# A change to a kernel

A Trainium2 kernel in raw Bass. Each change is traced through the code before it is run; then its result is given, and at the end why.

## The inputs

From the reference program:

~~~python
D_MODEL = 1024
BATCH = 1
SEQ = 256
DEPTH = 2
DEC_BATCH = 8
DEC_SEQ = 8
PAST_LEN = 1024
PAGE_SIZE = 128
BRANCH_W = 512
N_BRANCH = 4
A_HEADS = 4
A_DK = 128
A_DV = 128
B_HEADS = 8
B_Q_RANK = 384
B_KV_RANK = 256
B_NOPE = 64
B_ROPE = 32
B_VDIM = 64
C_CH = 512
C_WIDTH = 31
D_HEADS = 4
D_DK = 128
D_DV = 128
FFN_HIDDEN = -(-8 * D_MODEL // (3 * 256)) * 256
CHUNK = 128
Q_BLOCK = 128
ROPE_BASE = 10000.0
LN_EPS = 1e-5
RMS_EPS = 1e-6
DEEPNORM_ALPHA = (2 * DEPTH) ** 0.25
DEEPNORM_BETA = (8 * DEPTH) ** -0.25
CACHE_W = B_KV_RANK + B_ROPE
IN_SIZES = (A_HEADS * A_DK, A_HEADS * A_DK, A_HEADS * A_DV, A_HEADS * A_DV, A_HEADS, A_HEADS,
            B_Q_RANK, B_KV_RANK, B_ROPE,
            2 * C_CH,
            D_HEADS * D_DK, D_HEADS * D_DK, D_HEADS * D_DV, D_HEADS * D_DV,
            N_BRANCH * D_MODEL)
IN_OFFSETS = tuple(int(o) for o in np.cumsum(IN_SIZES)[:-1])
N_IN = int(sum(IN_SIZES))
A_F_OFFSET = IN_OFFSETS[4]
~~~

The reference program's inputs, by name, type and shape:

~~~text
x_prompt: float32 [1, 256, 1024]
x_sample: float32 [8, 8, 1024]
cache_mla: float32 [2, 80, 128, 288]
state_mlstm_C: float32 [2, 8, 4, 128, 128]
state_mlstm_n: float32 [2, 8, 4, 128]
state_mlstm_m: float32 [2, 8, 4]
state_conv: float32 [2, 8, 30, 512]
state_ret: float32 [2, 8, 4, 128, 128]
page_table: int32 [8, 8]
c_prompt: float32 [1, 1024]
c_sample: float32 [8, 1024]
w_ada: float32 [2, 1024, 6144]
b_ada: float32 [2, 6144]
w_in: float32 [2, 1024, 9896]
b_in: float32 [2, 9896]
mla_q_norm: float32 [2, 384]
mla_w_uq: float32 [2, 384, 768]
mla_kv_norm: float32 [2, 256]
mla_w_uk: float32 [2, 256, 8, 64]
mla_w_uv: float32 [2, 256, 8, 64]
conv_w: float32 [2, 31, 512]
conv_b: float32 [2, 512]
conv_ln_g: float32 [2, 512]
conv_ln_b: float32 [2, 512]
w_branch: float32 [2, 4, 512, 1024]
w_out: float32 [2, 1024, 1024]
ln1_g: float32 [2, 1024]
ln1_b: float32 [2, 1024]
w_ffn1: float32 [2, 1024, 2816]
w_ffn3: float32 [2, 1024, 2816]
w_ffn2: float32 [2, 2816, 1024]
ln2_g: float32 [2, 1024]
ln2_b: float32 [2, 1024]
~~~

## The kernel

This version passes the check below. Parts that the changes do not touch are left out, as marked.

~~~python
from contextlib import ExitStack
import numpy as np
import concourse.bass as bass
from concourse import mybir
from concourse.alu_op_type import AluOpType as ALU
F32 = mybir.dt.float32
F32R = mybir.dt.float32r
I32 = mybir.dt.int32
ACT = mybir.ActivationFunctionType
AX = mybir.AxisListType.X
P = 128
D_MODEL, SEQ, DEPTH, NB, TS, PAST, PAGE = 1024, 256, 2, 8, 8, 1024, 128
NS = NB * TS
T = SEQ + NS
KC = D_MODEL // P
H = 4
# ... lines 17 to 20 left out
FT = HID // P
# ... lines 22 to 24 left out
LN_EPS, RMS_EPS = 1e-5, 1e-6
QSCALE = P ** -0.5
BSCALE = (NOPE + ROPE) ** -0.5
NEG = -1.0e30
TOK = [(0, 128), (128, 128), (256, NS)]
W = 129
SAMP = slice(SEQ, T)
# ... lines 32 to 64 left out
BLOCKS += [("out", i) for i in range(4)] + FFN[:1] + [("ada", 20)] + FFN[1:2] + [("ada", 23)] + FFN[2:] + STAGED
# ... lines 66 to 72 stand in the diff
    for _b in BLOCKS[8:] if _l else BLOCKS:
        if (_l, _b) in ORDER or _b in STAGED:
            continue
        ORDER.append((_l, _b))
# ... lines 77 to 83 stand in the diff
TILES = (["small", "kv0", "kv1", "bq0", "bq1", "bq2"] + [f"{x}{i}" for x in ("aq", "ak", "av", "ao", "ca", "cg", "dq", "dk", "dv", "dg") for i in range(4)]
         + [f"g{n}_{i}" for n in range(4) for i in range(8)])
BIAS = {n: 48 + i for i, n in enumerate(TILES)}
SM = {}
# ... lines 88 to 91 left out
NSM = _at
# ... lines 93 to 153 left out
    c["eps"] = np.tile(np.array([[LN_EPS, RMS_EPS, 1.0, 0.0]], f), (P, 1))
# ... lines 155 to 167 left out
        self.waited, self.last = {}, {}
        self.layer = 0
    def sem(self, name):
        if name not in self.sems:
            self.sems[name] = self.ctx.enter_context(self.nc.semaphore(name))
        return self.sems[name]
    def ev(self, name, label, by=1, layer=None):
        key = name, self.layer if layer is None else layer, label
        self.total[name] = self.total.get(name, 0) + by
        assert key not in self.value, key
        self.value[key] = self.total[name]
        self.last[name.split("_")[0]] = (name, self.total[name])
        return self.sem(name), by
    def at(self, name, label, layer=None):
        return self.sem(name), self.known[name, self.layer if layer is None else layer, label] if self.known else 1
    def times(self, name, each, layer=None):
        return self.sem(name), each * ((self.layer if layer is None else layer) + 1)
def decoder_program(nc, a, known):
    ctx = ExitStack()
    with ctx:
        place = {}
# ... lines 189 to 193 left out
        C = Counts(nc, ctx, known)
        ev, at, times = C.ev, C.at, C.times
# ... lines 196 to 201 left out
        def cs(name):
            o, n = CAT[name]
            return const[:, o:o + n]
        ident, gather = cs("ident"), cs("gather")
        ones = cs("causal")[:, P:2 * P]
        smallw = sb("smallw", [P, NSM])
        def sw(name, i=0, n=1):
            o = (SM[name] if name in SM else BIAS[name]) + i
            return smallw[:, o:o + n]
        x = sb("x", [P, KC, T])
        u = sb("u", [P, KC, T])
        acc = sb("acc", [P, KC, T])
        ring = sb("ring", [P, RING, 2048])
# ... lines 215 to 217 left out
        mod = sb("mod", [P, 48, 9])
# ... lines 219 to 226 left out
        gt = sb("gt", [P, 4, T])
        tmp = sb("tmp", [P, 2, T])
        std = sb("std", [P, T])
        stats = sb("stats", [P, 128])
        pages = sb("pages", [1, NB * NPG], I32)
        wh = sb("wh", [P, 2, 1024], F32R)
# ... lines 233 to 245 left out
        vtok = part(3 * H * W, dict(n=3, h=H, d=W), "n h d")
# ... lines 247 to 251 left out
        qz = part(2 * 544, None, None)
        hh0 = used[0] - 2 * 512 - 2 * 544 - 3 * 512
        grow = part(6 * T, dict(r=6, t=T), "r t", start=hh0)[0:4]
        r4 = part(T, None, None, start=hh0 + 6 * T)
# ... lines 256 to 269 left out
        uhi, ulo = over("uhi", [P, KC, T], "u"), over("ulo", [P, KC, T], "x")
        wlx = over("wlx", [P, RING, 2048], "ring")
# ... lines 272 to 277 stand in the diff
        vlat = accf[:, 0:1024].rearrange("p (n f) -> p n f", n=2)
# ... lines 279 to 295 left out
        taps_ps = ctx.enter_context(nc.psum_tensor("taps_ps", [P, 512], F32))
# ... lines 297 to 301 left out
        def landed(eng, block, layer=None):
# ... lines 303 to 312 left out
        with nc.Block() as block:
            block_end = {}
            @block.tensor
            def _(pe):
# ... lines 317 to 331 left out
                def last_use(g, sem, name, layer=None):
                    block_end[g] = (sem, name, C.layer if layer is None else layer)
                for C.layer in range(DEPTH):
# ... lines 335 to 340 left out
                    def halves_tile(o, hi, q, n, name):
                        def low(k):
                            return nc.tensor.matmul(o, wlx[:, n % RING, k * P:(k + 1) * P], uhi[:, k, :], start=False, stop=False)
                        for first in (0, KC // 2):
                            half = range(first, first + KC // 2)
# ... lines 346 to 357 left out
                            if not first:
                                pe.wait_ge(*at("dve_u", "low"))
                                for k in half:
# ... lines 361 to 381 stand in the diff
                        low = wlx[:, n % RING, j * KC * P:(j + 1) * KC * P]
# ... lines 383 to 396 left out
                            nc.tensor.matmul(o, hi[:, k * P:(k + 1) * P], xl[:, k, :], start=False, stop=False).then_inc(*ev("pe_h", (q, j)))
                            nc.tensor.matmul(o, low[:, k * P:(k + 1) * P], xh[:, k, :], start=False, stop=True).then_inc(*ev("pe_z", name))
# ... lines 399 to 404 left out
                        for k in range(KC):
                            last = nc.tensor.matmul(o, low[:, k * P:(k + 1) * P], xh[:, k, :], start=False, stop=k == KC - 1)
                        last.then_inc(*ev("pe_z", name))
# ... lines 408 to 413 stand in the diff
                            else:
                                split_tile(q, n, j, name, free[j], uhi, ulo)
# ... lines 416 to 419 left out
                    def turn(p, layer=None):
                        layer = C.layer if layer is None else layer
                        turned[layer] = 2 * p + 2
                        pe.wait_ge(*at("act_mod", 2 * p + 1, layer))
                        ps = bank("m", ("adaT", p), ("dve_mod", ("sum", p)), layer)
                        for j in range(4):
                            last = nc.tensor.transpose(ps[:, j * P:(j + 1) * P], rowb[:, j // 2, j % 2 * P:(j % 2 + 1) * P], ident)
                        last.then_inc(*ev("pe_m", ("adaT", p), layer=layer))
                    def condition(i, layer):
                        if ("ada", i) in STAGED:
                            pe.wait_ge(*times("in_staged", 16 * len(STAGED), layer))
# ... lines 431 to 437 stand in the diff
                        last.then_inc(*ev("pe_z", ("ada", i), layer=layer))
                        if n is not None:
                            last_use(n, "pe_z", ("ada", i), layer)
                    def ada(a0, a1, through=True, layer=None):
                        layer = C.layer if layer is None else layer
                        for i in range(a0, a1):
                            condition(i, layer)
                            if i % 2 == 0 and turned[layer] < i:
                                turn(i // 2 - 1, layer)
                        if through:
                            turn(a1 // 2 - 1, layer)
# ... lines 449 to 456 left out
                    in_tiles(("small", "kv0"), [("dve_s", "kr"), ("act_b", ("sq", 0))], first=True)
# ... lines 458 to 620 left out
                            nc.tensor.transpose(ps[0:tn, 0:100], r4[0:100, t0:t0 + tn], ident[0:100, 0:100]).then_inc(*ev("pe_m", ("g4T", t)))
# ... lines 622 to 701 left out
                        nc.tensor.transpose(ps[0:NS, 0:NS], pb[0:NS, b % 2, 512:576], ident[0:NS, 0:NS]).then_inc(*ev("pe_m", ("snT", b)))
# ... lines 703 to 760 left out
                        def go():
                            if b >= 1:
                                sample_back(b - 1)
                            if b < NB:
                                sample_turn(b)
                            if b == CONV_NORM:
                                channel_sum("conv var", sqc, 4, ("act_cy", ("sq", 3)), ("act_cy", "std"))
                        return go
                    def at_the_end(b):
                        def go():
                            if b < NB:
                                sample_values(b)
                            else:
                                sample_out()
# ... lines 775 to 786 left out
                    def mean_part(which, k):
                        if k == 0:
                            bank("m", ("strips", which), ("act_n", ("strips", which)))
                        pe.wait_ge(*at("dve_r", ("r", which, k)))
                        g = 32 * (k % 4)
                        return nc.tensor.matmul(banks[C.layer, ("strips", which)][g:g + 32, 0:T], ones[:, 0:32], u[:, k, :], start=k < 4, stop=k >= 4)
                    def norm_mean(which, meanwhile=None):
                        for k in range(KC // 2, KC):
                            last = mean_part(which, k)
                        last.then_inc(*ev("pe_m", ("strips", which)))
                        if meanwhile:
# ... lines 798 to 814 stand in the diff
# ... lines 815 to 907 left out
                    def last_sums():
                        pe.wait_ge(*at("act_n", ("sqs", 2)))
                        ps = bank("m", ("var", 2), ("dve_r", ("xn", 2, KC - 1)))
                        nc.tensor.matmul(ps[:, 0:T], gather, std[:], start=True, stop=False)
                        pe.wait_ge(*at("dve_r", ("mu", 2, KC - 1)))
                        group("m", ("rest", 2), ("dve_r", ("mu all", 2)), [(ones, u[:, KC - 1, :])])
# ... lines 914 to 920 stand in the diff
                                pe.wait_ge(*at("dve_f", j))
                            if i % 16 == 0:
                                hi, lo = ffn_weights(FT + i // 16)
# ... lines 924 to 930 stand in the diff
                            elif i % 16 == 15:
                                last.then_inc(*ev("pe_z", ("ffn2", i // 16)))
# ... lines 933 to 946 stand in the diff
                    layer = C.layer if layer is None else layer
                    return a[name][(slice(layer, layer + 1),) + tuple(slice(None) for _ in range(len(a[name].shape) - 1))]
# ... lines 949 to 964 left out
                def load_small(layer):
                    sp.dma_start(smallw[:, 0:SM["ln2g"]], of(dram("small", layer), "p f")[:, 0:SM["ln2g"]]).then_inc(C.sem("in_small"), 16)
                def load_last_norm(layer):
                    sp.dma_start(smallw[:, SM["ln2g"]:], of(dram("small", layer), "p f")[:, SM["ln2g"]:]).then_inc(C.sem("in_ln2"), 16)
# ... lines 969 to 975 stand in the diff
# ... lines 976 to 1058 left out
                        sp.dma_start(x[:], a["o_y"] if C.layer else a["x"]).then_inc(C.sem("in_x"), 16)
# ... lines 1060 to 1067 left out
            def _(act):
                for C.layer in range(DEPTH):
                    def go(sem, label, out, in_, func, **kw):
                        in_turn(act, "act")
                        return nc.scalar.activation(out, in_, func, **kw).then_inc(*ev(sem, label))
# ... lines 1073 to 1075 left out
                    def m(name):
                        act.wait_ge(*at("pe_m", name))
                        return banks[C.layer, name]
# ... lines 1079 to 1088 left out
                    def high(q, halves=(0, 1), layer=None):
# ... lines 1090 to 1106 left out
                    if C.layer == 0:
                        act.wait_ge(pre["pre_c"], 16)
                        nc.scalar.activation(siluc[:, :, 0:9], mod[:, 0:KC, :], ACT.Silu).then_inc(pre["pre_act"], 1)
# ... lines 1110 to 1116 stand in the diff
                                if n // 4 == first // 4:
                                    act.wait_ge(*at("pe_z", ("ada", i)))
# ... lines 1119 to 1127 left out
                            for k in range(first, first + KC // 2):
                                prompt_high(k)
                                if k == first:
                                    act.wait_ge(*at("dve_u", ("s2", first)))
                                    go("act_uh", ("samples", first), uhi[:, first:first + KC // 2, SAMP], samples[:, first:first + KC // 2, :], ACT.Copy)
                        high(0, (1,))
# ... lines 1134 to 1143 stand in the diff
                    for i, name in enumerate(("kv0", "kv1", "bq0", "bq1", "bq2")):
# ... lines 1145 to 1147 left out
                        go("act_b", ("z", i), ckv[:, i, :] if i < 2 else bqz[:, i - 2, :], ps[:, 0:T], ACT.Identity, bias=sw(name))
                        go("act_b", ("sq", i), sq5[:, i, :], ps[:, 0:T], ACT.Square, bias=sw(name))
# ... lines 1150 to 1155 stand in the diff
                    for r in range(2):
                        go("act_q", ("qr", r), qr[:, r, :], z(("uq", 4 + r))[:, 0:T], ACT.Copy)
# ... lines 1158 to 1167 left out
                    def prompt_exp(h):
                        for i in range(2):
                            act.wait_ge(*at("dve_pa", ("nm", h, i)))
                            go("act_pa", ("e", h, i), pp[:, i, 0:(i + 1) * P], pp[:, i, 0:(i + 1) * P], ACT.Exp,
                               bias=stats[:, 4 + i:5 + i], scale=BSCALE, accum_out=stats[:, 8 + i:9 + i])
# ... lines 1173 to 1378 left out
                    def squares(which):
                        for k in range(KC):
                            act.wait_ge(*at("dve_r", ("mu", which, k)))
                            nc.scalar.activation(acc[:, k, :], u[:, k, :], ACT.Square).then_inc(*ev("act_n", ("sq", which, k)))
                        go("act_n", ("std", which), std[:], m(("var", which))[:, 0:T], ACT.Sqrt, bias=cs("eps")[:, 0:1], scale=1.0 / D_MODEL)
# ... lines 1384 to 1452 left out
                            ada(a_, a_ + 1, C.layer + 1)
# ... lines 1454 to 1480 stand in the diff
                    def V():
                        in_turn(dve, "dve")
                        return nc.vector
# ... lines 1484 to 1486 left out
                    def m(name):
                        dve.wait_ge(*at("pe_m", name))
                        return banks[C.layer, name]
# ... lines 1490 to 1501 left out
                    def modulate_halves():
                        def per_batch(v):
                            return v[:, :, 1:9].rearrange("p k (b t) -> p k b t", t=1).to_broadcast([P, KC // 2, NB, TS])
                        samples = taps_ps[:, :].rearrange("p (k t) -> p k t", k=KC)
                        for first in (0, KC // 2):
# ... lines 1507 to 1512 left out
                            V().tensor_scalar_add(sc, sc, 1.0).then_inc(*ev("dve_u", ("sc", first)))
                            dve.wait_ge(*at("dve_u", ("sc", first)))
                            dve.wait_ge(pre["pre_x"], 16)
                            ds = samples[:, half, :].rearrange("p k (b t) -> p k b t", b=NB)
                            V().tensor_tensor(ds, x[:, half, SAMP].rearrange("p k (b t) -> p k b t", b=NB), per_batch(sc), ALU.mult).then_inc(*ev("dve_u", ("s1", first)))
                            dve.wait_ge(*at("dve_u", ("s1", first)))
                            V().tensor_tensor(ds, ds, per_batch(sh), ALU.add).then_inc(*ev("dve_u", ("s2", first)))
                            if first:
                                dve.wait_ge(*at("act_hq", (0, 0)))
                                V().tensor_tensor(low_ring(SPLIT[0])[:, 0:512], ring_of(SPLIT[0])[:, 0:512], wh[:, 0, 0:512], ALU.subtract).then_inc(*ev("dve_u", "low"))
# ... lines 1523 to 1525 left out
                                V().tensor_scalar(held[k], x[:, k, 0:SEQ], mod[:, KC + k, 0:1], mod[:, k, 0:1], ALU.mult, ALU.add).then_inc(*ev("dve_u", ("p", k)))
                            dve.wait_ge(*at("act_uh", ("samples", first)))
                            V().tensor_tensor(ulo[:, half, SAMP], samples[:, half, :], uhi[:, half, SAMP], ALU.subtract).then_inc(*ev("dve_ul", ("samples", first)))
                            for k in mine:
                                dve.wait_ge(*at("act_uh", k))
# ... lines 1531 to 1553 stand in the diff
                    if C.layer == 0:
                        nc.vector.memset(siluc[:, :, 9:32], 0.0).then_inc(pre["pre_dve"], 1)
# ... lines 1556 to 1563 stand in the diff
                    V().tensor_scalar_add(grow[:, 0, :], ps[0:4, 0:T], sw("small")[0:4]).then_inc(*ev("dve_s", "i"))
                    V().tensor_scalar_add(grow[:, 5, :], ps[32:36, 0:T], sw("small")[32:36]).then_inc(*ev("dve_s", "f"))
                    V().tensor_scalar_add(krz[64:96, :], ps[64:96, 0:T], sw("small")[64:96]).then_inc(*ev("dve_s", "kr"))
# ... lines 1567 to 1652 left out
                            V().tensor_tensor(pp[:, i, 0:n], m(("ps", h, i))[:, 0:n], cs("negP")[:, 256 - n:256], ALU.add).then_inc(*ev("dve_pa", ("s", h, i)))
# ... lines 1654 to 1969 left out
                    for k in range(KC):
                        gated(1, k // 4 * 4, k % 4)
# ... lines 1972 to 1977 stand in the diff
                        mean = m(("mean", 2))
                        V().scalar_tensor_tensor(out=u[:, d, :], in0=mean[:, 0:T], scalar=part, in1=u[:, d, :], op0=ALU.mult, op1=ALU.add
                                               ).then_inc(*ev("dve_r", "ax centred"))
# ... lines 1981 to 1986 stand in the diff
                                        ALU.mult).then_inc(*ev("dve_r", ("g", 2, d)))
# ... lines 1988 to 1990 left out
                        nc.vector.tensor_tensor(u[:, d, SAMP], ps[:, SAMP], u[:, d, SAMP], ALU.add).then_inc(*ev("dve_r", ("mu", 2, d)))
                    def variance_late():
                        dve.wait_ge(*at("act_n", "rest squared"))
                        V().scalar_tensor_tensor(out=tmp[:, 1, :], in0=m(("var", 2))[:, 0:T], scalar=1.0 / D_MODEL, in1=gt[:, 1, :], op0=ALU.mult,
                                               op1=ALU.subtract).then_inc(*ev("dve_r", ("var", 2)))
                        rest = m(("rest", 2))
# ... lines 1997 to 2006 left out
                            nc.vector.tensor_scalar_mul(x[:, half, :], x[:, half, :], ALPHA).then_inc(*ev("dve_r", ("ax", half.start)))
# ... lines 2008 to 2017 left out
                            nc.vector.tensor_tensor(u[:, d, SAMP], ps[:, SAMP], x[:, d, SAMP], ALU.add).then_inc(*ev("dve_r", ("r", 1, d)))
                    def residual(which, name, g, src_x, split=None):
                        for d in range(KC):
                            if split:
# ... lines 2022 to 2028 stand in the diff
                            dve.wait_ge(*at("dve_mod", 11 if which == 1 else 23))
                            nc.vector.tensor_scalar_mul(ps[:, 0:SEQ], ps[:, 0:SEQ], mod[:, g + d, 0:1]).then_inc(*ev("dve_r", ("gp", which, d)))
# ... lines 2031 to 2039 left out
                    def centre(which):
                        ps = m(("mean", which))
                        for k in range(KC):
                            nc.vector.scalar_tensor_tensor(out=u[:, k, :], in0=ps[:, 0:T], scalar=-1.0 / D_MODEL, in1=u[:, k, :], op0=ALU.mult,
                                                   op1=ALU.add).then_inc(*ev("dve_r", ("mu", which, k)))
                    def deviation(which):
                        dve.wait_ge(*at("act_n", ("std", which)))
                        V().reciprocal(banks[C.layer, ("var", which)][:, 0:T], std[:]).then_inc(*ev("dve_r", ("rs", which)))
                        dve.wait_ge(*at("dve_r", ("rs", which)))
                        return banks[C.layer, ("var", which)][:, 0:T]
# ... lines 2050 to 2053 left out
                    def nine(name):
                        return sw(name, 0, KC).rearrange("p (k c) -> p k c", c=1).to_broadcast([P, KC, 9])
# ... lines 2056 to 2060 left out
                    V().tensor_tensor(sh, sh, shifted, ALU.add).then_inc(*ev("dve_u2", "sh"))
# ... lines 2062 to 2092 left out
                        V().tensor_tensor(ps[:, 0:T], ps[:, 0:T], std[:], ALU.mult).then_inc(*ev("dve_r", ("fr", name)))
                        nc.vector.tensor_copy(own, ps[:, T:T + 9]).then_inc(*ev("dve_r", ("fb", name)))
# ... lines 2095 to 2099 left out
                            nc.vector.tensor_tensor(x[:, k, :], u[:, k, :], rstd, ALU.mult).then_inc(*ev("dve_r", ("xn", 1, k)))
# ... lines 2101 to 2120 left out
                    V().tensor_tensor(ds, xs, sc_, ALU.mult).then_inc(*ev("dve_u2", "s1"))
                    dve.wait_ge(*at("dve_u2", "s1"))
                    V().tensor_tensor(ds, ds, sh_, ALU.add).then_inc(*ev("dve_u2", "s2"))
# ... lines 2124 to 2137 left out
                    for j in range(FOLDED, FT):
# ... lines 2139 to 2144 left out
                        elif j <= FOLDED + KC:
                            k = j - FOLDED - 1
                            if k >= KC // 2:
                                dve.wait_ge(*at("pool_x", k))
# ... lines 2149 to 2165 stand in the diff
                    def G():
                        in_turn(pool, "pool")
                        return nc.gpsimd
                    def low(q, halves=(0, 1)):
                        for i in halves:
                            pool.wait_ge(*at("act_hq", (q, i)))
                            half = slice(i * 1024, (i + 1) * 1024)
# ... lines 2173 to 2201 stand in the diff
                    for name in ("kv1", "bq1", "ao0"):
# ... lines 2203 to 2277 left out
                    for q in range(FFN_BLOCKS):
# ... lines 2279 to 2287 left out
                        if q == FOLDED + 1:
                            pool.wait_ge(*at("act_x", "samples"))
                            for k in range(KC // 2, KC):
                                G().tensor_tensor(xlo[:, k, :], acc[:, k, :], xhi[:, k, :], ALU.subtract).then_inc(*ev("pool_xl", k))
# ... lines 2292 to 2300 stand in the diff
            end = first
# ... lines 2302 to 2322 left out
    small = np.zeros((L, P, NSM), f)
# ... lines 2324 to 2382 left out
def kernel(**inputs):
# ... lines 2384 to 2396 left out
    L = DEPTH
# ... lines 2398 to 2408 left out
~~~

## The check

Each version is built for the chip and then run in the instruction-level simulator with its race detector on. The run must end, and the outputs must be finite and agree with the reference within bounds. A version can fail by a data race, a semaphore race, a deadlock, NaN or inf, wrong values, a read of memory that it has not written, or a refusal by the build. The simulator fills memory that was never written with NaN and refuses most reads of bytes that still belong to an earlier tile.

## Change 1, to the kernel above

~~~diff
--- before.py
+++ after.py
@@ -66,7 +66,7 @@
 NBLK = len(BLOCKS)
 SPLIT = [b for b in BLOCKS if b[0] in ("in", "out")]
 RING = 3
-ADA_BEHIND = {2 + a: a for a in range(6)}
+ADA_BEHIND = {2 + a: a for a in range(8)}
 ORDER = []
 for _l in range(DEPTH):
     _more = _l < DEPTH - 1
@@ -77,7 +77,7 @@
         if _more and _b[0] == "ffn2" and _b[1] - 1 in ADA_BEHIND:
             ORDER.append((_l + 1, ("ada", ADA_BEHIND[_b[1] - 1])))
     if _more:
-        ORDER += [(_l + 1, ("ada", 6)), (_l + 1, ("in", "small", "kv0")), (_l + 1, ("ada", 7))]
+        ORDER += [(_l + 1, ("in", "small", "kv0"))]
 PLACE = {b: g for g, b in enumerate(ORDER)}
 assert len(ORDER) == DEPTH * (NBLK - len(STAGED)) == len(PLACE)
 ARENA = 16512
@@ -272,6 +272,7 @@
         ghi, glo = over("ghi", [P, KC, T], "arena"), over("glo", [P, KC, T], "arena", KC * T)
         hhi, hlo = over("hhi", [P, FT, T], "arena"), over("hlo", [P, FT, T], "arena", FT * T)
         folded0 = (FT + FOLDED) * T
+        normed2, x1 = (nc.alloc_sbuf_tensor_at(n_, [P, KC, T], F32, offset=place["y"] + 4 * o_) for n_, o_ in (("normed2", 4096), ("x1", 0)))
         chi, clo = over("chi", [P, KC, WF], "arena", folded0), over("clo", [P, KC, WF], "arena", folded0 + KC * WF)
         staged = {b: arena[:, o:o + 2048] for b, o in zip(STAGED, (2 * KC * T, folded0 + 2 * KC * WF))}
         accf = acc[:].rearrange("p k t -> p (k t)")
@@ -361,21 +362,34 @@
                                     low(k)
                         last.then_inc(*ev("pe_z", name))
                     def opening_tile(q, n, name, freed_by):
-                        o, hi = bank("z", name, freed_by)[:, 0:T], wh[:, 0, :]
                         pe.wait_ge(*at("act_hq", (q, 0)))
-                        if C.layer == 0:
-                            return halves_tile(o, hi, q, n, name)
-                        pe.wait_ge(*at("act_uh", "samples"))
-                        pe.wait_ge(*at("pool_l", (q, 0)))
+                        halves_tile(bank("z", name, freed_by)[:, 0:T], wh[:, 0, :], q, n, name)
+                    def opening_pair(q, n, names, free):
+                        out = [bank("z", name, f)[:, 0:T] for name, f in zip(names, free)]
+                        def high(j, k, values, start=False):
+                            return nc.tensor.matmul(out[j], wh[:, j, k * P:(k + 1) * P], values[:, k, :], start=start, stop=False)
+                        def low(j, k, stop=False):
+                            return nc.tensor.matmul(out[j], wlx[:, n % RING, (j * KC + k) * P:(j * KC + k + 1) * P], uhi[:, k, :], start=False, stop=stop)
+                        for j in range(2):
+                            pe.wait_ge(*at("act_hq", (q, j)))
+                            pe.wait_ge(*at("pool_l", (q, j)))
                         for k in range(KC):
+                            if k % (KC // 2) == 0:
+                                pe.wait_ge(*at("act_uh", ("samples", k)))
                             pe.wait_ge(*at("act_uh", k))
-                            nc.tensor.matmul(o, hi[:, k * P:(k + 1) * P], uhi[:, k, :], start=k == 0, stop=False)
-                            nc.tensor.matmul(o, wlx[:, n % RING, k * P:(k + 1) * P], uhi[:, k, :], start=False, stop=False)
-                        pe.wait_ge(*at("dve_ul", "samples"))
+                            for j in range(2):
+                                high(j, k, uhi, k == 0)
+                                if k < KC - 1:
+                                    low(j, k)
                         for k in range(KC):
+                            if k % (KC // 2) == 0:
+                                pe.wait_ge(*at("dve_ul", ("samples", k)))
                             pe.wait_ge(*at("dve_ul" if k < KC // 2 else "pool_ul", k))
-                            last = nc.tensor.matmul(o, hi[:, k * P:(k + 1) * P], ulo[:, k, :], start=False, stop=k == KC - 1)
-                        last.then_inc(*ev("pe_z", name))
+                            for j in range(2):
+                                last = high(j, k, ulo)
+                        last.then_inc(*ev("pe_h", (q, 1)))
+                        for j in range(2):
+                            low(j, KC - 1, True).then_inc(*ev("pe_z", names[j]))
                     def split_tile(q, n, j, name, freed_by, xh, xl, ready=None):
                         o, hi = bank("z", name, freed_by)[:, 0:T], wh[:, j, :]
                         pe.wait_ge(*at("act_hq", (q, j)))
@@ -408,6 +422,10 @@
                     def in_tiles(names, free, first=False, fill=(None, None)):
                         q = SPLIT.index(("in",) + names)
                         n, _ = weights(("in",) + names)
+                        if first and C.layer:
+                            opening_pair(q, n, names, free)
+                            last_use(n, "pe_z", names[1])
+                            return
                         for j, name in enumerate(names):
                             if first and j == 0:
                                 opening_tile(q, n, name, free[j])
@@ -431,7 +449,7 @@
                             n, w = None, staged["ada", i]
                         else:
                             n, w = weights(("ada", i), layer)
-                        ps = bank("m" if layer and i < 6 or i >= 22 else "z", ("ada", i), ("act_mod", i), layer)
+                        ps = bank("m" if layer and i < 8 or i >= 22 else "z", ("ada", i), ("act_mod", i), layer)
                         for k in range(KC):
                             g = 32 * (k % 4)
                             last = nc.tensor.matmul(ps[g:g + 32, 0:256], siluc[:, k, :], w[:, k * 256:(k + 1) * 256], start=k < 4, stop=k >= 4)
@@ -798,17 +816,6 @@
                             meanwhile()
                         pe.wait_ge(*at("act_n", ("strips", which)))
                         group("m", ("mean", which), ("dve_r", ("mu", which, KC - 1)), [(gather, std[:])])
-                    def norm_sums(which):
-                        norm_mean(which)
-                        if C.layer + 1 < DEPTH:
-                            ada(6, 7, through=False, layer=C.layer + 1)
-                        ps = bank("m", ("var", which), ("dve_r", ("xn", which, KC - 1)))
-                        for k in range(KC):
-                            pe.wait_ge(*at("act_n", ("sq", which, k)))
-                            last = nc.tensor.matmul(ps[:, 0:T], ones, acc[:, k, :], start=k == 0, stop=k == KC - 1)
-                        last.then_inc(*ev("pe_m", ("var", which)))
-                        if C.layer + 1 < DEPTH:
-                            ada(7, 8, layer=C.layer + 1)
                     for i in range(4):
                         n, w = weights(("out", i))
                         q = SPLIT.index(("out", i))
@@ -914,7 +921,7 @@
                         pe.wait_ge(*at("act_n", ("sq", 2, KC - 1)))
                         nc.tensor.matmul(ps[:, 0:T], ones, acc[:, KC - 1, :], start=False, stop=True).then_inc(*ev("pe_m", ("var", 2)))
                     for d in range(KC):
-                        ps = bank("z", ("fo", d), ("dve_r", ("r" if d < KC - 1 or C.layer < DEPTH - 1 else "mu", 2, d)))
+                        ps = bank("z", ("fo", d), ("dve_r", ("r" if d < KC - 1 else "mu", 2, d)))
                         for j in range(FT):
                             i = d * FT + j
                             if d == 0:
@@ -924,7 +931,7 @@
                             if i % 16 == 8:
                                 pe.wait_ge(*at("pool_w", FT + i // 16))
                             last = three(ps[:, 0:T], hi, lo, i % 16, hhi[:, j, :], hlo[:, j, :], j == 0, j == FT - 1)
-                            if d == KC - 1 and C.layer == DEPTH - 1:
+                            if d == KC - 1:
                                 early_sums(j)
                             if j == FT - 1:
                                 last.then_inc(*ev("pe_z", ("fo", d)))
@@ -933,14 +940,9 @@
                             if i % 16 == 15 and i // 16 in ADA_BEHIND and C.layer + 1 < DEPTH:
                                 a_ = ADA_BEHIND[i // 16]
                                 ada(a_, a_ + 1, through=False, layer=C.layer + 1)
-                            if i // 16 == 8 and i % 16 == 15 and C.layer + 1 < DEPTH:
-                                turn(2, C.layer + 1)
-                    if C.layer == DEPTH - 1:
-                        last_sums()
-                    else:
-                        for k in range(KC // 2):
-                            mean_part(2, k)
-                        norm_sums(2)
+                            if i == 168 and C.layer + 1 < DEPTH:
+                                turn(3, C.layer + 1)
+                    last_sums()
             @block.sync
             def _(sp):
                 def dram(name, layer=None):
@@ -969,7 +971,7 @@
                 def store_y(layer):
                     for k in (0, KC // 2):
                         sp.wait_ge(*at("act_n", ("x", 2, k + KC // 2 - 1), layer))
-                        sp.dma_start(a["o_y"][:, k:k + KC // 2, :], x[:, k:k + KC // 2, :]).then_inc(C.sem("out_y"), 16)
+                        sp.dma_start(a["o_y"][:, k:k + KC // 2, :], (x if layer == DEPTH - 1 else x1)[:, k:k + KC // 2, :]).then_inc(C.sem("out_y"), 16)
                 def load_pages(b):
                     r = b % 2
                     pgs = [sp.value_load(pages[0:1, b * NPG + g:b * NPG + g + 1], min_val=0, max_val=POOL - 1) for g in range(NPG)]
@@ -1110,7 +1112,7 @@
                     act.wait_ge(*times("in_small", 16))
                     samples = taps_ps[:, :].rearrange("p (k t) -> p k t", k=KC)
                     def prompt_high(k):
-                        go("act_uh", k, uhi[:, k, 0:SEQ], x[:, k, 0:SEQ], ACT.Identity, bias=mod[:, k, 0:1], scale=mod[:, KC + k, 0:1])
+                        go("act_uh", k, uhi[:, k, 0:SEQ], (normed2 if C.layer else x)[:, k, 0:SEQ], ACT.Identity, bias=mod[:, k, 0:1], scale=mod[:, KC + k, 0:1])
                     if C.layer == 0:
                         for first in (0, KC // 2):
                             for n, i in enumerate(ADA_FIRST):
@@ -1134,10 +1136,15 @@
                     else:
                         act.wait_ge(*at("dve_u", "sc"))
                         for k in range(KC):
+                            act.wait_ge(*at("dve_r", ("xn", 2, k), C.layer - 1))
                             prompt_high(k)
-                            if k == 0:
-                                act.wait_ge(*at("dve_u", "s2"))
-                                go("act_uh", "samples", uhi[:, :, SAMP], samples, ACT.Copy)
+                            if k % (KC // 2) == KC // 2 - 1:
+                                first = k - KC // 2 + 1
+                                act.wait_ge(*at("dve_u", ("s2", first)))
+                                go("act_uh", ("samples", first), uhi[:, first:k + 1, SAMP], samples[:, first:k + 1, :], ACT.Copy)
+                        for k in range(KC):
+                            nc.scalar.activation(x1[:, k, :], normed2[:, k, :], ACT.Identity, bias=sw("ln2b", k), scale=sw("ln2g", k)
+                                                 ).then_inc(*ev("act_n", ("x", 2, k), layer=C.layer - 1))
                     act.wait_ge(pre["pre_const"], 16)
                     after("small", 0)
                     after("kv0", 1)
@@ -1150,6 +1157,8 @@
                     go("act_b", "std kv", std[:], m("rms_kv")[:, 0:T], ACT.Sqrt, bias=cs("eps")[:, 1:2], scale=1.0 / KVR)
                     go("act_b", "std bq", tmp[:, 0, :], m("rms_bq")[:, 0:T], ACT.Sqrt, bias=cs("eps")[:, 1:2], scale=1.0 / QR)
                     for h in (0, 1):
+                        if C.layer and h == 0:
+                            act.wait_ge(*times("out_y", 32, C.layer - 1))
                         go("act_a", ("ao", h), y[:, 0, h, :], z(f"ao{h}")[:, 0:T], ACT.Sigmoid, bias=sw(f"ao{h}"))
                     for j in range(4):
                         go("act_q", ("even", j), q96[0:64, 2 * j, :], z(("uq", j))[0:64, 0:T], ACT.Copy)
@@ -1454,27 +1463,25 @@
                     if C.layer + 1 < DEPTH:
                         high(0, layer=C.layer + 1)
                     go("act_n", "early", stats[:, 31:32], ones[:, 0:1], ACT.Sqrt)
+                    if C.layer + 1 < DEPTH:
+                        ada(7, 8, C.layer + 1)
                     mean_strips(2)
-                    if C.layer + 1 < DEPTH:
-                        ada(6, 7, C.layer + 1)
-                        squares(2)
-                        ada(7, 8, C.layer + 1)
-                    else:
-                        for k in range(KC - 1):
-                            act.wait_ge(*at("dve_r", ("mu", 2, k)))
-                            nc.scalar.activation(acc[:, k, :], u[:, k, :], ACT.Square).then_inc(*ev("act_n", ("sq", 2, k)))
-                        go("act_n", ("sqs", 2), std[:], m(("sqs", 2))[:, 0:T], ACT.Copy)
-                        act.wait_ge(*at("dve_r", ("mu", 2, KC - 1)))
-                        go("act_n", ("sq", 2, KC - 1), acc[:, KC - 1, :], u[:, KC - 1, :], ACT.Square)
-                        ps = m(("rest", 2))
-                        go("act_n", "rest", gt[:, 0, :], ps[:, 0:T], ACT.Copy, scale=-1.0 / D_MODEL)
-                        go("act_n", "rest squared", gt[:, 1, :], ps[:, 0:T], ACT.Square, scale=1.0 / D_MODEL)
-                        act.wait_ge(*at("dve_r", ("var", 2)))
-                        go("act_n", ("std", 2), std[:], tmp[:, 1, :], ACT.Sqrt, bias=cs("eps")[:, 0:1])
-                    act.wait_ge(*times("in_ln2", 16))
-                    for k in range(KC):
-                        act.wait_ge(*at("dve_r", ("xn", 2, k)))
-                        nc.scalar.activation(x[:, k, :], u[:, k, :], ACT.Identity, bias=sw("ln2b", k)).then_inc(*ev("act_n", ("x", 2, k)))
+                    for k in range(KC - 1):
+                        act.wait_ge(*at("dve_r", ("mu", 2, k)))
+                        nc.scalar.activation(acc[:, k, :], u[:, k, :], ACT.Square).then_inc(*ev("act_n", ("sq", 2, k)))
+                    go("act_n", ("sqs", 2), std[:], m(("sqs", 2))[:, 0:T], ACT.Copy)
+                    act.wait_ge(*at("dve_r", ("mu", 2, KC - 1)))
+                    go("act_n", ("sq", 2, KC - 1), acc[:, KC - 1, :], u[:, KC - 1, :], ACT.Square)
+                    ps = m(("rest", 2))
+                    go("act_n", "rest", gt[:, 0, :], ps[:, 0:T], ACT.Copy, scale=-1.0 / D_MODEL)
+                    go("act_n", "rest squared", gt[:, 1, :], ps[:, 0:T], ACT.Square, scale=1.0 / D_MODEL)
+                    act.wait_ge(*at("dve_r", ("var", 2)))
+                    go("act_n", ("std", 2), std[:], tmp[:, 1, :], ACT.Sqrt, bias=cs("eps")[:, 0:1])
+                    if C.layer == DEPTH - 1:
+                        act.wait_ge(*times("in_ln2", 16))
+                        for k in range(KC):
+                            act.wait_ge(*at("dve_r", ("xn", 2, k)))
+                            nc.scalar.activation(x[:, k, :], u[:, k, :], ACT.Identity, bias=sw("ln2b", k)).then_inc(*ev("act_n", ("x", 2, k)))
             @block.vector
             def _(dve):
                 for C.layer in range(DEPTH):
@@ -1531,23 +1538,27 @@
                                 V().tensor_tensor(ulo[:, k, 0:SEQ], held[k], uhi[:, k, 0:SEQ], ALU.subtract).then_inc(*ev("dve_ul", k))
                     def modulate():
                         sc, sh = mod[:, KC:2 * KC, :], mod[:, 0:KC, :]
-                        V().tensor_scalar_add(sc, sc, 1.0).then_inc(*ev("dve_u", "sc"))
-                        dve.wait_ge(*at("dve_u", "sc"))
-                        dve.wait_ge(*at("act_n", ("x", 2, KC - 1), C.layer - 1))
-                        def per_batch(v):
-                            return v[:, :, 1:9].rearrange("p k (b t) -> p k b t", t=1).to_broadcast([P, KC, NB, TS])
                         samples = taps_ps[:, :].rearrange("p (k t) -> p k t", k=KC)
-                        ds = samples.rearrange("p k (b t) -> p k b t", b=NB)
-                        V().tensor_tensor(ds, x[:, :, SAMP].rearrange("p k (b t) -> p k b t", b=NB), per_batch(sc), ALU.mult).then_inc(*ev("dve_u", "s1"))
-                        dve.wait_ge(*at("dve_u", "s1"))
-                        V().tensor_tensor(ds, ds, per_batch(sh), ALU.add).then_inc(*ev("dve_u", "s2"))
                         def prompt(k):
                             return mps[k][:, 0:SEQ]
+                        for first in (0, KC // 2):
+                            half = slice(first, first + KC // 2)
+                            def per_batch(v):
+                                return v[:, half, 1:9].rearrange("p k (b t) -> p k b t", t=1).to_broadcast([P, KC // 2, NB, TS])
+                            for k in range(first, first + KC // 2):
+                                scaled2(k)
+                            ds = samples[:, half, :].rearrange("p k (b t) -> p k b t", b=NB)
+                            dve.wait_ge(*at("dve_r", ("xn", 2, first + KC // 2 - 1), C.layer - 1))
+                            V().tensor_tensor(ds, normed2[:, half, SAMP].rearrange("p k (b t) -> p k b t", b=NB), per_batch(sc), ALU.mult
+                                            ).then_inc(*ev("dve_u", ("s1", first)))
+                            dve.wait_ge(*at("dve_u", ("s1", first)))
+                            V().tensor_tensor(ds, ds, per_batch(sh), ALU.add).then_inc(*ev("dve_u", ("s2", first)))
                         for k in range(KC // 2):
-                            V().tensor_scalar(prompt(k), x[:, k, 0:SEQ], sc[:, k, 0:1], sh[:, k, 0:1], ALU.mult, ALU.add).then_inc(*ev("dve_u", ("p", k)))
-                        dve.wait_ge(*times("out_y", 32, C.layer - 1))
-                        dve.wait_ge(*at("act_uh", "samples"))
-                        V().tensor_tensor(ulo[:, :, SAMP], samples, uhi[:, :, SAMP], ALU.subtract).then_inc(*ev("dve_ul", "samples"))
+                            V().tensor_scalar(prompt(k), normed2[:, k, 0:SEQ], sc[:, k, 0:1], sh[:, k, 0:1], ALU.mult, ALU.add).then_inc(*ev("dve_u", ("p", k)))
+                        for first in (0, KC // 2):
+                            half = slice(first, first + KC // 2)
+                            dve.wait_ge(*at("act_uh", ("samples", first)))
+                            V().tensor_tensor(ulo[:, half, SAMP], samples[:, half, :], uhi[:, half, SAMP], ALU.subtract).then_inc(*ev("dve_ul", ("samples", first)))
                         for k in range(KC // 2):
                             dve.wait_ge(*at("act_uh", k))
                             V().tensor_tensor(ulo[:, k, 0:SEQ], prompt(k), uhi[:, k, 0:SEQ], ALU.subtract).then_inc(*ev("dve_ul", k))
@@ -1556,8 +1567,6 @@
                     if C.layer == 0:
                         modulate_halves()
                     else:
-                        ada(6, 8)
-                        dve.wait_ge(*at("dve_mod", 7))
                         modulate()
                     dve.wait_ge(pre["pre_const"], 16)
                     ps = z("small")
@@ -1972,6 +1981,19 @@
                         if k:
                             sum_low(k - 1)
                     sum_low(KC - 1)
+                    def next_modulation():
+                        def nine(name):
+                            return sw(name, 0, KC).rearrange("p (k c) -> p k c", c=1).to_broadcast([P, KC, 9])
+                        ada(6, 8, C.layer + 1)
+                        dve.wait_ge(*times("in_ln2", 16))
+                        dve.wait_ge(*at("dve_mod", 7, C.layer + 1))
+                        sc, sh = mod[:, KC:2 * KC, :], mod[:, 0:KC, :]
+                        shifted = tmp[:, 0, 0:9 * KC].rearrange("p (k c) -> p k c", k=KC)
+                        V().scalar_tensor_tensor(out=shifted, in0=sc, scalar=1.0, in1=nine("ln2b"), op0=ALU.add, op1=ALU.mult).then_inc(*ev("dve_u2", "next b"))
+                        dve.wait_ge(*at("dve_u2", "next b"))
+                        V().tensor_tensor(sh, sh, shifted, ALU.add).then_inc(*ev("dve_u2", "next sh"))
+                        V().scalar_tensor_tensor(out=sc, in0=sc, scalar=1.0, in1=nine("ln2g"), op0=ALU.add, op1=ALU.mult
+                                               ).then_inc(*ev("dve_u", "sc", layer=C.layer + 1))
                     def centre_early():
                         d, part = KC - 1, -1.0 / (D_MODEL - P)
                         V().tensor_scalar_mul(u[:, d, :], x[:, d, :], ALPHA).then_inc(*ev("dve_r", "ax"))
@@ -1981,6 +2003,8 @@
                         for k in range(d):
                             nc.vector.scalar_tensor_tensor(out=u[:, k, :], in0=mean[:, 0:T], scalar=part, in1=u[:, k, :], op0=ALU.mult,
                                                    op1=ALU.add).then_inc(*ev("dve_r", ("mu", 2, k)))
+                        if C.layer + 1 < DEPTH:
+                            next_modulation()
                         ps = z(("fo", d))
                         V().tensor_tensor(ps[:, SAMP].rearrange("p (b t) -> p b t", b=NB), ps[:, SAMP].rearrange("p (b t) -> p b t", b=NB),
                                         mod[:, 40 + d, 1:9].rearrange("p (b t) -> p b t", t=1).to_broadcast([P, NB, TS]),
@@ -2022,7 +2046,7 @@
                                 for q in range(FT + 1, FFN_BLOCKS):
                                     if max(0, (16 * (q - FT - 1)) // FT) == d:
                                         split(q)
-                            if which == 2 and d == KC - 1 and C.layer == DEPTH - 1:
+                            if which == 2 and d == KC - 1:
                                 centre_early()
                                 break
                             ps = z((name, d))
@@ -2149,17 +2173,18 @@
                             V().tensor_scalar(x[:, k, :], x[:, k, :], sw("ln1g", k), sw("ln1b", k), ALU.mult,
                                             ALU.add).then_inc(*ev("dve_r", ("x", 1, k)))
                     residual(2, "fo", 40, x, split)
-                    if C.layer < DEPTH - 1:
-                        centre(2)
-                        rstd = deviation(2)
-                    else:
-                        rstd = variance_late()
-                    dve.wait_ge(*times("in_ln2", 16))
-                    for k in range(KC):
-                        if C.layer == DEPTH - 1 and k >= 3:
-                            dve.wait_ge(*at("pool_mu", k))
-                        nc.vector.scalar_tensor_tensor(out=u[:, k, :], in0=u[:, k, :], scalar=sw("ln2g", k), in1=rstd, op0=ALU.mult,
-                                               op1=ALU.mult).then_inc(*ev("dve_r", ("xn", 2, k)))
+                    rstd = variance_late()
+                    def scaled2(k, rstd=rstd, layer=C.layer):
+                        if k >= 3:
+                            dve.wait_ge(*at("pool_mu", k, layer))
+                        nc.vector.tensor_tensor(normed2[:, k, :], u[:, k, :], rstd, ALU.mult).then_inc(*ev("dve_r", ("xn", 2, k), layer=layer))
+                    if C.layer == DEPTH - 1:
+                        dve.wait_ge(*times("in_ln2", 16))
+                        for k in range(KC):
+                            if k >= 3:
+                                dve.wait_ge(*at("pool_mu", k))
+                            nc.vector.scalar_tensor_tensor(out=u[:, k, :], in0=u[:, k, :], scalar=sw("ln2g", k), in1=rstd, op0=ALU.mult,
+                                                   op1=ALU.mult).then_inc(*ev("dve_r", ("xn", 2, k)))
             @block.gpsimd
             def _(pool):
                 for C.layer in range(DEPTH):
@@ -2173,29 +2198,30 @@
                             G().tensor_tensor(low_ring(SPLIT[q])[:, half], ring_of(SPLIT[q])[:, half], wh[:, i, :], ALU.subtract).then_inc(*ev("pool_l", (q, i)))
                     def low_of(name, *halves):
                         low([q for q, b in enumerate(SPLIT) if name in b[1:]][0], halves or (0, 1))
-                    if C.layer:
-                        low_of("small")
-                        pool.wait_ge(*at("pe_z", ("fo", KC - 1), C.layer - 1))
-                    G().memset(r4[:], 0.0).then_inc(*ev("pool_z", "r4"))
-                    G().memset(qz, 0.0).then_inc(*ev("pool_z", "qz"))
-                    G().memset(vtok[:, :, :, P:W], 1.0).then_inc(*ev("pool_z", "ones"))
+                    def clear():
+                        G().memset(r4[:], 0.0).then_inc(*ev("pool_z", "r4"))
+                        G().memset(qz, 0.0).then_inc(*ev("pool_z", "qz"))
+                        G().memset(vtok[:, :, :, P:W], 1.0).then_inc(*ev("pool_z", "ones"))
                     if C.layer == 0:
+                        clear()
                         pool.wait_ge(pre["pre_x"], 16)
                         pool.wait_ge(*at("dve_u", ("sc", KC // 2)))
                     else:
-                        pool.wait_ge(*at("act_n", ("x", 2, KC - 1), C.layer - 1))
                         pool.wait_ge(*at("dve_u", "sc"))
                     mine = range(KC // 2 if C.layer else KC - 2, KC)
                     for k in mine:
-                        G().tensor_scalar(acc[:, k, 0:SEQ], x[:, k, 0:SEQ], mod[:, KC + k, 0:1], mod[:, k, 0:1], ALU.mult, ALU.add).then_inc(*ev("pool_u", k))
-                    if C.layer:
-                        pool.wait_ge(*times("out_y", 32, C.layer - 1))
-                    else:
+                        if C.layer:
+                            pool.wait_ge(*at("dve_r", ("xn", 2, k), C.layer - 1))
+                        G().tensor_scalar(acc[:, k, 0:SEQ], (normed2 if C.layer else x)[:, k, 0:SEQ], mod[:, KC + k, 0:1], mod[:, k, 0:1], ALU.mult,
+                                        ALU.add).then_inc(*ev("pool_u", k))
+                    if C.layer == 0:
                         pool.wait_ge(*at("act_hq", (0, 0)))
                         G().tensor_tensor(low_ring(SPLIT[0])[:, 512:1024], ring_of(SPLIT[0])[:, 512:1024], wh[:, 0, 512:1024], ALU.subtract).then_inc(*ev("pool_l", (0, 0)))
                     for k in mine:
                         pool.wait_ge(*at("act_uh", k))
                         G().tensor_tensor(ulo[:, k, 0:SEQ], acc[:, k, 0:SEQ], uhi[:, k, 0:SEQ], ALU.subtract).then_inc(*ev("pool_ul", k))
+                    if C.layer:
+                        clear()
                     if C.layer == 0:
                         low_of("small", 1)
                         pool.wait_ge(pre["pre_const"], 16)
@@ -2292,9 +2318,16 @@
                         pool.wait_ge(*at("act_w", (q, 1)))
                         G().tensor_tensor(wlo[q % 2][:, 1024:2048], ring_of(FFN[q])[:, 1024:2048], whi[q % 2][:, 1024:2048],
                                         ALU.subtract).then_inc(*ev("pool_w", q))
-                pool.wait_ge(*at("act_n", "rest"))
-                for k in range(3, KC):
-                    nc.gpsimd.tensor_tensor(u[:, k, :], u[:, k, :], gt[:, 0, :], ALU.add).then_inc(*ev("pool_mu", k))
+                    if C.layer + 1 < DEPTH:
+                        g = PLACE[C.layer + 1, SPLIT[0]]
+                        for i in range(2):
+                            pool.wait_ge(*at("act_hq", (0, i), C.layer + 1))
+                            half = slice(i * 1024, (i + 1) * 1024)
+                            G().tensor_tensor(wlx[:, g % RING, half], ring[:, g % RING, half], wh[:, i, :], ALU.subtract
+                                            ).then_inc(*ev("pool_l", (0, i), layer=C.layer + 1))
+                    pool.wait_ge(*at("act_n", "rest"))
+                    for k in range(3, KC):
+                        nc.gpsimd.tensor_tensor(u[:, k, :], u[:, k, :], gt[:, 0, :], ALU.add).then_inc(*ev("pool_mu", k))
         nc.all_engine_barrier()
         numbers = sorted(s.num for s in C.sems.values())
         for first in (n for n in numbers if n - 1 not in numbers):
~~~

### Trace

1. The hunks, in order.
- `ADA_BEHIND` grows to 8 entries; `ORDER` loses the trailing ada 6 and 7.
- New tensors `normed2` and `x1`, [P, 8, 320] fp32, placed over `y` at element offsets 4096 and 0.
- PE: `opening_tile` serves layer 0 only; new `opening_pair` opens two "z" banks, waits on `act_hq`, `pool_l`, `act_uh`, `dve_ul`, `pool_ul`, raises `pe_h` (q,1) and `pe_z`.
- `in_tiles` calls `opening_pair` for layer 1.
- `condition`: ada 6, 7 of layer 1 move to "m" banks.
- `norm_sums` is removed; `early_sums` and `last_sums` run in both layers; `turn(2)` becomes `turn(3)` at i == 168.
- SP: `store_y(0)` reads `x1`.
- ACT: `prompt_high` reads `normed2`; samples are copied by halves; `x1` is written with `ln2g`, `ln2b`; "ao0" waits on `out_y` 32; the layer tail takes the late-variance path.
- DVE: `modulate` calls `scaled2`; `next_modulation` folds `ln2g`, `ln2b` into `mod`; `centre_early` and `variance_late` run in both layers.
- Pool: `clear()` moves later in layer 1; `pool_u` reads `normed2`; `pool_l` (0,i) is issued at the end of layer 0; `pool_mu` moves inside the loop.

2. `ORDER` count. Keys run 2..9. `ffn2` holds 8·22/16 = 11 weight blocks, and PE's `i // 16` runs 0..10, so all eight ada blocks fit and the assert balances, given the numbering that already placed keys 2..7.

3. Turns. `ada(a_, a_+1, through=False)` turns for even i: i=2 gives turn(0), i=4 turn(1), i=6 turn(2) at i = 143, the point of the old explicit `turn(2)`. ada 7 runs at i = 159, `turn(3)` at 168, waiting on `act_mod` 7. ACT issues `ada(7, 8, C.layer + 1)` before `mean_strips(2)`, needing `pe_z` ("ada", 7). ACT's ada 6 must now come from the loop ending at line 1453, whose head is left out. No cycle appears in the printed waits.

4. Does DVE block PE in `centre_early`? `next_modulation` needs ("adaT", 3) from i = 168, after the mean, before `z(("fo", 7))` at i = 175. PE then waits on ("mu", 2, 7), which DVE raises after that. The chain is linear.

5. The algebra. (xn·g + b)(1+sc) + sh = xn·g(1+sc) + [b(1+sc) + sh]. `shifted` = (sc+1)·ln2b, `sh` += `shifted`, then `sc` = (sc+1)·ln2g; the `next b` wait and `V()` keep the read of `sc` ahead of its rewrite. `in_ln2` 16 guards `ln2g`, `ln2b`. All operands start at partition 0 in SBUF. Readers of "sh" wait on `dve_u` "sc", issued after "next sh" through `in_turn`. Values agree with the old form.

6. `normed2` and `x1`. Bytes: `x1` covers 0..10240 of `y`, `normed2` 16384..26624; they are disjoint. The size of `y` is left out. `scaled2(k)` writes `normed2[k]` and raises ("xn", 2, k) for layer 0; ACT, Pool and DVE's sample halves each wait on it (k = 3 and 7 for the halves). The `x1` loop follows ACT's waits for all eight k. `store_y` waits on ("x", 2, 3) and ("x", 2, 7), and `y[:, 0, 0]` is rewritten only after `out_y` 32. Other writers of `y` in layer 1 are left out.

7. `ulo` lies over `x`. The removed `out_y` wait protected the store's read of `x`, which now reads `x1`. Layer 0's last readers of `x` are DVE's residual and "ax"; DVE's `ulo` writes follow through `V()`, Pool's through `act_uh` k, which follows ("xn", 2, k). Closed.

8. `uhi` lies over `u`: `over("uhi", [P, KC, T], "u")`, same shape, so `uhi[k]` is `u[k]`. `prompt_high(k)` waits on ("xn", 2, k), after `scaled2(k)` has read `u[k]`. The sample copy waits on ("s2", first), after the half's four `scaled2`. Pool's `pool_mu` k ≥ 3 precedes `scaled2(k)`. PE's ("rest", 2) matmul reads `u[7]`; `pool_mu` 7 waits on `act_n` "rest", which waited on that matmul. But ACT's Square of `u[7]` precedes "rest" through `go`, so that closes too.

9. The lines that finish `u[0..2]` in `variance_late` are left out. `scaled2` uses plain `nc.vector` as its first instruction after `rstd`; the wait on `rstd` sits in those lines as well.

10. `opening_pair` accumulation. Each bank gets `start` at k = 0 only, in its own bank. Per tile: 8 hi·uhi, 7 low·uhi, 8 hi·ulo, then low at k = 7 with `stop`. All 24 terms are present. `pe_h` (q,1) rides on the last `wh` reader, high(1, 7, ulo). Is ("pe_h", (0,0)) expected in layer 1? The old `opening_tile` for layer 1 raised only `pe_z`, so no such key existed. `last_use` names `names[1]`, the final `wlx` reader; matmuls complete in program order, as the Trainium skill states under "TensorE: Matmul & The Clock Gate".

11. Pool's early `pool_l`. `wlx` lies over `ring`, so it is in place, after `act_hq` (0,i), which read the slot. With ada 7 no longer behind it, slot g % 3 is next refilled after `last_use`. Counts: `pool_l` (0,0), (0,1) of layer 1 keep their order. ACT issues `high(0, layer+1)` before "rest". No cycle.

12. Does `smallw` change under the moved `x1` loop? `ln2g`, `ln2b` of layer 0 are now read by ACT inside layer 1. `load_last_norm(1)` overwrites those columns; where it is issued and what it waits for lie in lines 976 to 1058, left out. A wait on ("x", 2, 7) of layer 0, or a place after `store_y(0)`, keeps its meaning, as the label moved with the read. `load_small` stops below `ln2g`.

13. `acc` on Pool. `pool_u` writes `acc[4..7, 0:256]`. The last readers are PE's "sqs" and "var" matmuls. ("xn", 2, k) follows `rstd`, which follows `m(("var", 2))`. Ordered.

14. `clear()` in layer 1 lost the wait on ("fo", 7). It now follows `act_uh` 7, hence ("xn", 2, 7), hence DVE's `z(("fo", 7))`. The `hhi`, `hlo` reads are complete before the arena memsets.

15. `tmp[:, 0, 0:72]` and `gt[:, 0:2]` in layer 0. `shifted` is DVE-written; earlier ACT users of `tmp` finish before the FFN output that DVE has waited on. Layer 1's rewrites of `gt` follow `pool_mu` through `scaled2`, which gates the opening matmuls and so every gate tile. `mps[0..3]` and `taps_ps` take DVE writes after `scaled2(7)`, the last reader of `rstd`, with `in_turn` between. The bank waits on ("xn", 2, 7) of layer 0 are raised before DVE needs layer 1's PE output.

16. Weighing. No printed line gives a certain fault. The open points are the size of `y` (a refusal or overlap), the guard on `load_last_norm(1)`, and bank rotation, all in omitted lines. The riskiest new access is ACT's write of `uhi[k]` over `u[k]` while `scaled2` still reads later k, closed by `act.wait_ge(*at("dve_r", ("xn", 2, k), C.layer - 1))`. The forecast is a pass, with a data race as the likeliest alternative.

Verdict before the run: it passes the check (chance of passing: 62 in 100).

### Result

The version failed with a data race.

~~~text
PsumBankConflict: PSUM bank conflict (core 0): DVE WRITE(taps_ps) and the earlier Activation READ(taps_ps) both use PSUM bank 7, partitions 0-31, and nothing orders them: the earlier instruction is Activation instruction #505 and engine DVE is only synchronized with Activation instructions through #500.
Prior Instruction I-15719 : ACT Activation wait:S[act_uh]>=14 out=[dt.float32r@uhi_55_set+256:[[2560, 128], [320, 4], [1, 64]]] in=[dt.float32@taps_ps_set:[[512, 128], [1, 256]], 0, 1, 0] func=ActivationFunctionType.Copy  update:S[act_uh]++1
Current Instruction I-20099 : DVE TensorTensor wait:S[dve_r]>=122 out=[dt.float32@taps_ps_set+256:[[512, 128], [1, 256]]] in=[dt.float32@normed2_62_set+1536:[[2560, 128], [320, 4], [1, 64]], dt.float32@mod_set+109:[[432, 128], [9, 4], [1, 8], [0, 8]]] op=AluOpType.mult  update:S[dve_u]++1
~~~

## Trying a fix

In the message ACT's `act_uh` ("samples", 0) copies taps_ps columns 0-255 into uhi. DVE's multiply writes taps_ps+256 from normed2+1536 (4·320+256), so it is ("s1", 4). The columns differ, but both lie in bank 7. ACT's copy is #505; DVE has synchronized only through #500. The change split `modulate` by halves: ("s2", 0) releases ACT's copy, while DVE runs four `scaled2` and writes the other half without waiting. `modulate_halves` waits for each half's copy before starting the next. DVE needs that wait before ("s1", 4). The same slip follows: the subtraction of half 0 waits only for copy 0 and reads bank 7 while ACT's copy of half 4 may read it. Both subtractions must wait for ("samples", KC // 2).

~~~diff
--- before.py
+++ after.py
@@ -1549,4 +1549,6 @@
                                 scaled2(k)
                             ds = samples[:, half, :].rearrange("p k (b t) -> p k b t", b=NB)
+                            if first:
+                                dve.wait_ge(*at("act_uh", ("samples", 0)))
                             dve.wait_ge(*at("dve_r", ("xn", 2, first + KC // 2 - 1), C.layer - 1))
                             V().tensor_tensor(ds, normed2[:, half, SAMP].rearrange("p k (b t) -> p k b t", b=NB), per_batch(sc), ALU.mult
@@ -1558,5 +1560,5 @@
                         for first in (0, KC // 2):
                             half = slice(first, first + KC // 2)
-                            dve.wait_ge(*at("act_uh", ("samples", first)))
+                            dve.wait_ge(*at("act_uh", ("samples", KC // 2)))
                             V().tensor_tensor(ulo[:, half, SAMP], samples[:, half, :], uhi[:, half, SAMP], ALU.subtract).then_inc(*ev("dve_ul", ("samples", first)))
                         for k in range(KC // 2):
~~~

DVE and ACT now take turns on bank 7. ACT's copy of half 0 needs only `xn` 0..3 and ("s2", 0), and its copy of half 4 needs `xn` 4..7 and ("s2", 4), all raised before DVE's matching wait, so no cycle arises. No count or space changes. The remaining risk is a hidden second fault: `opening_pair` opens its second bank early, perhaps one that `mps` uses, and the size of `y` and the guard on `load_last_norm(1)` are not printed. Chance of passing: 70 in 100.

The patched version passed the check.

The run confirms the two waits together, though not on a chip; neither hunk ran alone. The patch cures the fault. The message names only the pair that the first hunk orders; the second hunk's pair is read from the code. "Both subtractions must wait" is too strong: the first could instead run before ("s1", 4). "needs only" omits ACT's earlier waits on `in_small` and on `dve_u` "sc", the latter raised in layer 0. "without waiting" holds only for ACT's copy: DVE does wait on `pool_mu` and `dve_r` there. The `mps` bank risk was a guess at left-out lines.

## Why change 1 failed

The rule is in the Trainium skill, "PSUM — Partial Sum Buffer": two engines must not use one bank × quadrant at once, even on disjoint columns or read against read. On a chip, an overlap in time raises status 1004 and can corrupt the read. The old `modulate` wrote the whole bank before ACT's single copy, and DVE's subtraction waited for that copy.

The trace in hindsight. Step 15 is the only step that names `taps_ps`: "`mps[0..3]` and `taps_ps` take DVE writes after `scaled2(7)`". That is false for the first half, whose `s1` and `s2` come after `scaled2(3)` and before `scaled2(4)`. The step also never listed ACT as a user of the bank.

Step 8 noted "The sample copy waits on ("s2", first)" and closed it for the SBUF side, `uhi` over `u`. It did not ask what holds DVE back while that copy reads PSUM.

The evidence was printed: `[P, 512], F32` is 2 KiB per partition, one bank, and the new loop in `modulate` that raises `s1` and `s2` has no `act_uh` wait. Step 16's "No printed line gives a certain fault" was therefore wrong, and its list of open points, "all in omitted lines", left this one out. The byte ranges in step 6 and the 24 terms in step 10 recount correctly.

To carry over. When a change splits a hand-over between two engines through a PSUM tensor into column pieces, check whether the pieces share a bank. If they do, any two accesses by the two engines to the same 32-partition quadrant of that bank, reads included, must be ordered one after the other, even when they touch different pieces.
